# A change to a kernel

A Trainium2 kernel in Tile. Each change is traced through the code before it is run; then its result is given, and at the end why.

## The inputs

From the reference program:

~~~python
D_MODEL = 1024
BATCH = 1
SEQ = 1024
DEPTH = 1
GDN_HEADS = 4
GDN_DK = 128
GDN_DV = 128
GDN_CONV = 4
GDN_CHUNK = 64
NSA_HEADS = 8
NSA_KV_HEADS = 2
NSA_DH = 64
CMP_BLOCK = 32
CMP_STRIDE = 16
CMP_HIDDEN = 256
SEL_BLOCK = 64
SEL_TOPK = 16
SEL_Q_BLOCK = 64
WINDOW = 512
WIN_Q_BLOCK = 128
FORCE_SCORE = 1e9
D_FF = 2816
FFN_CONV = 3
DN_ALPHA = (2 * DEPTH) ** 0.25
DN_BETA = (8 * DEPTH) ** -0.25
LN_EPS = 1e-5
RMS_EPS = 1e-6
GDN_QK = GDN_HEADS * GDN_DK
GDN_VW = GDN_HEADS * GDN_DV
NSA_QW = NSA_HEADS * NSA_DH
NSA_KVW = NSA_KV_HEADS * NSA_DH
IN_SIZES = (GDN_QK, GDN_QK, GDN_VW, GDN_VW, GDN_HEADS, GDN_HEADS,
            NSA_QW, NSA_KVW, NSA_KVW, NSA_KVW, NSA_KVW, NSA_KVW, NSA_KVW, 3 * NSA_HEADS,
            2 * D_MODEL)
D_IN = sum(IN_SIZES)
IN_SPLIT = [int(v) for v in np.cumsum(IN_SIZES)[:-1]]
kernel_name = "hybrid_gdn_nsa_convffn_deepnorm"
~~~

## The kernel

This version passes the check below. Parts that the changes do not touch are left out, as marked.

~~~python
import functools
import math
from contextlib import ExitStack
import concourse.bass as bass
import concourse.tile as tile
from concourse import mybir
from concourse.masks import make_identity
from concourse._compat import with_exitstack
F32 = mybir.dt.float32
F32R = mybir.dt.float32r
BF = mybir.dt.bfloat16
I32 = mybir.dt.int32
AF = mybir.ActivationFunctionType
OP = mybir.AluOpType
AX = mybir.AxisListType
T = 1024
D = 1024
NT = T // 128
KT = D // 128
NFF = 2816 // 128
MS = {mybir.EngineType.PE}
LNLAG = 3
CY = 12
CGB = 3
LF1, LF2 = (6, 7), (5, 6, 7)
WO2 = 1
Y0 = 4
WOS = [4, 5, 6, 7, 8, 9, 10, 11]
UNITS = [(t, g) for t in (1, 2, 3, 4, 5, 6, 7, 0) for g in range(2)]
PRE = [0.0, 0.04, 0.07, 0.1, 0.14, 0.2] + [0.72 + 0.05 * i for i in range(8)]
SCAN = [1.13 + 0.085 * i for i in range(8)] + [1.81, 1.86, 1.92]
def PLAN(z, M, QKV, F):
    return [[F(z, 1)] + M(3), QKV(1) + M(1), [F(z, 2)] + M(2), QKV(2) + M(1),
            [F(z, 3)] + M(2), QKV(3), M(3), M(3), M(1)]
HS = (slice(0, 512), slice(512, 1024))
ALPHA = 2.0 ** 0.25
BIG = 1e30
C_GQ, C_GK, C_GV, C_Z, C_BA, C_NQ = 0, 512, 1024, 1536, 2048, 2056
C_KC, C_VC, C_KS, C_VS, C_KW, C_VW, C_MIX = 2568, 2696, 2824, 2952, 3080, 3208, 3360
@with_exitstack
def hybrid_block_kernel(ctx: ExitStack, tc: tile.TileContext, x, w_in, gdn_conv_w, gdn_a_log,
                        gdn_dt_bias, gdn_norm_w, cmp_pos_k, cmp_w1_k, cmp_w2_k, cmp_pos_v,
                        cmp_w1_v, cmp_w2_v, w_branch_gdn, w_branch_nsa, w_out, ln1_g, ln1_b,
                        w_up, ffn_conv_w, w_down, ln2_g, ln2_b, out):
    nc = tc.nc
    PE, V, A, G = nc.tensor, nc.vector, nc.scalar, nc.gpsimd
    x2 = x[0]
    out2 = out[0]
    w_in, w_up, w_down, w_out = w_in[0], w_up[0], w_down[0], w_out[0]
    w_a, w_b = w_branch_gdn[0], w_branch_nsa[0]
    const = ctx.enter_context(tc.tile_pool(name="const", bufs=1))
    stream = ctx.enter_context(tc.tile_pool(name="stream", bufs=3))
    small = ctx.enter_context(tc.tile_pool(name="small", bufs=2))
    S6 = ctx.enter_context(tc.tile_pool(name="s6", bufs=6))
    psb = ctx.enter_context(tc.tile_pool(name="psb", bufs=2, space=bass.MemoryType.PSUM))
    pss = ctx.enter_context(tc.tile_pool(name="pss", bufs=4, space=bass.MemoryType.PSUM))
    dram = ctx.enter_context(tc.tile_pool(name="dram", bufs=1, space=bass.MemoryType.DRAM))
    def big():
        return psb.tile([128, 1024], F32, name="big", tag="big")
    def sm():
        return pss.tile([128, 512], F32, name="sm", tag="sm")
    def wtile():
        return stream.tile([128, 1024], F32, name="w", tag="w")
    def htile(tag):
        return stream.tile([128, 1024], F32R, name=tag, tag=tag)
    def split(w, n=1024):
        wh, wl = htile("wh"), htile("wl")
        A.activation(wh[:, :n], w[:, :n], AF.Copy)
        G.tensor_tensor(wl[:, :n], w[:, :n], wh[:, :n].bitcast(F32), op=OP.subtract)
        return wh, wl
    def load_cols(w, c0, nk, n=128):
        t = wtile()
        nc.sync.dma_start(t[:, :nk * n].rearrange("p (k c) -> p k c", c=n),
                          w.rearrange("(k p) c -> p k c", p=128)[:, :, c0:c0 + n])
        return t
    def mm(o, a, b, start=True, stop=True):
        PE.matmul(o, a, b, start=start, stop=stop, skip_group_check=True)
    ident = const.tile([128, 128], F32, name="ident")
    make_identity(nc, ident)
    identr = const.tile([128, 128], F32R, name="identr")
    V.tensor_copy(identr, ident)
    xT = {}
    for hf in range(2):
        for p in "hl":
            xT[p, hf] = S6.tile([128, KT, 512], F32R, name=f"xT{p}{hf}", tag="s")
    def row_bcast(src, n, name, pool=const, tag=None):
        t = pool.tile([128, n], F32, name=name, tag=tag or name)
        nc.sync.dma_start(t, bass.AP(tensor=src.tensor, offset=src.offset, ap=[[0, 128], [1, n]]))
        return t
    def asel(o, i, pattern, op, fill, base, cm):
        G.affine_select(out=o, in_=i, pattern=pattern, compare_op=op, fill=fill, base=base,
                        channel_multiplier=cm)
    ones = const.tile([128, 128], F32, name="ones")
    V.memset(ones, 1.0)
    gmask_cm = ctx.enter_context(ExitStack())
    gmask = gmask_cm.enter_context(tc.tile_pool(name="gmask", bufs=1))
    xin_cm = ctx.enter_context(ExitStack())
    xin = xin_cm.enter_context(tc.tile_pool(name="xin", bufs=1))
    zero = xin.tile([128, 128], F32, name="zero")
    V.memset(zero, 0.0)
    xi = [xin.tile([128, D], F32, name=f"x{tt}") for tt in range(NT)]
    vS = S6.tile([128, NT, 2, 4, 64], F32R, name="vS", tag="s")
    sp = gmask.tile([128, NT, 32], F32, name="sp")
    def load_x(tt):
        nc.sync.dma_start(xi[tt], x2[tt * 128:(tt + 1) * 128, :])
    for tt in range(2):
# ... lines 107 to 115 left out
        wh, wl = split(w, nk * 288)
        for k in range(nk):
            vw.append((wh[:, k * 288:(k + 1) * 288], wl[:, k * 288:(k + 1) * 288]))
    for tt in range(2, NT):
        load_x(tt)
    def turn_x(tt):
        ps = big()
        for k in range(KT):
            PE.transpose(ps[:, k * 128:(k + 1) * 128], xi[tt][:, k * 128:(k + 1) * 128], ident)
        psv = ps.rearrange("p (k c) -> p k c", k=KT)
        hf, o = tt // 4, (tt % 4) * 128
        A.activation(xT["h", hf][:, :, o:o + 128], psv, AF.Copy)
        V.tensor_tensor(xT["l", hf][:, :, o:o + 128], psv,
                        xT["h", hf][:, :, o:o + 128].bitcast(F32), op=OP.subtract)
    def v_group(tt):
        hf, o = tt // 4, (tt % 4) * 128
        ps = sm()[:, :288]
# ... lines 133 to 137 left out
        pv = ps[:, :256].rearrange("p (b g d) -> p b g d", b=2, g=2)
# ... lines 139 to 142 left out
    with tc.manual_schedule(engines=MS):
        turn_x(0)
        for tt in range(NT):
# ... lines 146 to 148 left out
    triu = gmask.tile([128, 128], F32, name="triu")
    asel(triu, ones, [[1, 128]], OP.is_ge, 0.0, 0, -1)
    mdt = gmask.tile([128, 128], BF, name="mdt")
    asel(mdt, zero[:, :128], [[1, 128]], OP.is_ge, -BIG, 0, -1)
    mds = gmask.tile([128, 128], BF, name="mds")
    asel(mds, zero[:, :128], [[-1, 128]], OP.is_ge, BIG, -1, 1)
    levm = {}
    for b in (16, 32, 64):
        m = gmask.tile([128, 128], BF, name=f"lev{b}")
# ... lines 158 to 164 left out
    eye = gmask.tile([32, 16, 16], F32, name="eye")
# ... lines 166 to 168 left out
    zimg = [dram.tile([4, 16512], F32, name=f"zimg{i}") for i in range(2)]
    aimg = [dram.tile([4, 16512], F32, name=f"aimg{i}") for i in range(2)]
    def full_image(img):
        return bass.AP(tensor=img.tensor, offset=img.offset, ap=[[128, 128], [16512, 4], [1, 128]])
    def diag_blocks(img):
        return bass.AP(tensor=img.tensor, offset=img.offset, ap=[[2064, 32], [128, 16], [1, 16]])
    zz = xin.tile([128, 512], F32, name="zz")
# ... lines 176 to 178 left out
    def chan_cols(src, taps, tiles, name):
        st = xin.tile([128, 1024], F32, name="st", tag="st", bufs=2)[:tiles, :taps * 128].rearrange("p (k c) -> p k c", k=taps)
        nc.sync.dma_start(st, src.rearrange("k (j p) -> j k p", p=128))
        o = const.tile([128, taps, tiles], F32, name=name)
        ps = sm()
        for k in range(taps):
            PE.transpose(ps[:, k * tiles:(k + 1) * tiles], st[:, k, :], ident[:tiles, :tiles])
        V.tensor_copy(o, ps[:, :taps * tiles].rearrange("p (k j) -> p k j", k=taps))
        return o
    gcw = chan_cols(gdn_conv_w[0], 4, 12, "gcw")
    fcw = chan_cols(ffn_conv_w[0], 3, 2 * NFF, "fcw")
    nrw = chan_cols(gdn_norm_w, 1, 1, "nrw")
    nwh = const.tile([128, 1], F32, name="nwh")
    V.tensor_scalar(nwh, nrw[:, 0, :], 0.5, None, op0=OP.mult)
    def pos_cols(src, name):
        st = xin.tile([128, 1024], F32, name="st", tag="st", bufs=2)[:32, :128].rearrange("l (u d) -> l u d", u=2)
        nc.sync.dma_start(st, bass.AP(tensor=src.tensor, offset=src.offset,
                                      ap=[[64, 32], [0, 2], [1, 64]]))
        ps = sm()
        PE.transpose(ps[:, :32], st.rearrange("l u d -> l (u d)"), ident[:32, :32])
        o = const.tile([128, 32], F32, name=name)
        V.tensor_copy(o, ps[:, :32])
        return o
    peT = {"k": pos_cols(cmp_pos_k, "pek"), "v": pos_cols(cmp_pos_v, "pev")}
    def ctile(name, shape):
        return const.tile([128] + shape, F32, name=name)
    gates = ctile("gates", [NT, 24])
    A.activation(gates, sp[:, :, 0:24], AF.Tanh, scale=0.5)
    V.tensor_scalar(gates, gates, 0.5, 0.5, op0=OP.mult, op1=OP.add)
    beta = ctile("beta", [NT, 4])
    A.activation(beta, sp[:, :, 24:28], AF.Tanh, scale=0.5)
    V.tensor_scalar(beta, beta, 0.5, 0.5, op0=OP.mult, op1=OP.add)
# ... lines 211 to 215 left out
    s1 = ctile("s1", [NT, 4])
    s2 = ctile("s2", [NT, 4])
    s3 = ctile("s3", [NT, 4])
    A.activation(s0, av, AF.Abs)
    A.activation(s0, s0, AF.Exp, scale=-1.0)
    V.tensor_scalar(s1, s0, 1.0, None, op0=OP.add)
# ... lines 222 to 224 left out
    V.tensor_tensor(s2, s2, s3, op=OP.mult)
    V.tensor_scalar(s1, s1, 1.0, None, op0=OP.is_equal)
    V.tensor_tensor(s2, s2, s1, op=OP.add)
    V.tensor_tensor(s2, s2, s0, op=OP.mult)
    V.tensor_scalar(av, av, 0.0, None, op0=OP.max)
    V.tensor_tensor(s2, s2, av, op=OP.add)
# ... lines 231 to 238 left out
    ps = sm()
# ... lines 240 to 242 left out
    ps = sm()
# ... lines 244 to 246 left out
    V.tensor_tensor(egd, plv, gc, op=OP.subtract)
    A.activation(egd, egd, AF.Exp)
    A.activation(egc, gc, AF.Exp)
    mhalf = const.tile([128, 1], F32, name="mhalf")
    V.memset(mhalf, -0.5)
    def rsqrt(o, i, n):
        G.tensor_tensor(o, i, mhalf.to_broadcast([128, n]), op=OP.pow)
    def half(ps, hf):
        return ps[hf] if isinstance(ps, tuple) else ps[:, HS[hf]]
    def chan_gen(ps, ws, xs):
        nk = len(ws)
        for hf in range(2):
# ... lines 259 to 264 left out
        for hf in range(2):
            for k in range(nk):
                mm(half(ps, hf), ws[k][1], xs["h", hf][:, k, :], False, k == nk - 1)
                yield
    def chan_mm(ps, ws, xs):
        for _ in chan_gen(ps, ws, xs):
            pass
    def ktiles(wh, wl, k0=0, k1=KT):
        return [(wh[:, k * 128:(k + 1) * 128], wl[:, k * 128:(k + 1) * 128]) for k in range(k0, k1)]
    def proj_gen(c0, use, halves=False):
        ws = ktiles(*split(load_cols(w_in, c0, KT)))
        ps = (sm(), sm()) if halves else big()
        yield from chan_gen(ps, ws, xT)
        use(ps)
    xin_cm.close()
    gA = S6.tile([128, 4, T], F32, name="gA", tag="s")
    sig = [dram.tile([128, T], F32, name=f"sig{j}") for j in range(16)]
    gd = tc.tile_pool(name="gdn", bufs=2)
    with gd as gp:
        def th_():
            return gp.tile([128, 512], F32, name="th", tag="th", bufs=3)
        def g5(tag, bufs=2):
            return gp.tile([128, 4, 128], F32, name=tag, tag=tag, bufs=bufs)
        def bc(col):
            return col[:, :, None].to_broadcast([128, 4, 128])
        def v4(ps):
            return ps.rearrange("p (c i) -> p c i", c=4)
        def z_gen(j):
            def use(ps):
                for hs in HS:
                    th = th_()
                    A.activation(th, ps[:, hs], AF.Tanh, scale=0.5)
                    V.scalar_tensor_tensor(gA[:, j, hs], th, 1.0, ps[:, hs], op0=OP.add, op1=OP.mult)
                    V.tensor_scalar(gA[:, j, hs], gA[:, j, hs], nwh, None, op0=OP.mult)
            return proj_gen(C_Z + j * 128, use)
        acts = {}
        def act_gen(i, h):
            j = 4 * i + h
            def use(ps):
                acc = gp.tile([128, T], F32, name="sil", tag="sil", bufs=4)
                for hs in HS:
                    A.activation(acc[:, hs], ps[:, hs], AF.Copy, scale=gcw[:, 3, j:j + 1])
                    for s in (1, 2, 3):
                        a, b = max(hs.start, s), hs.stop
                        V.scalar_tensor_tensor(acc[:, a:b], ps[:, a - s:b - s], gcw[:, 3 - s, j:j + 1],
                                               acc[:, a:b], op0=OP.mult, op1=OP.add)
                    th = th_()
                    A.activation(th, acc[:, hs], AF.Tanh, scale=0.5)
                    V.scalar_tensor_tensor(acc[:, hs], th, 1.0, acc[:, hs], op0=OP.add, op1=OP.mult)
                acts[i, h] = acc
            return proj_gen((C_GQ, C_GK, C_GV)[i] + h * 128, use)
        def mix_gen(j):
            def use(ps):
                for hs in HS:
                    th = th_()
                    A.activation(th, ps[:, hs], AF.Tanh, scale=0.5)
                    V.tensor_scalar(th, th, 0.5, 0.5, op0=OP.mult, op1=OP.add)
                    nc.sync.dma_start(sig[j][:, hs], th)
            return proj_gen(C_MIX + j * 128, use)
        csl = [slice(c * 128, (c + 1) * 128) for c in range(4)]
        def pre(h, hf, st):
# ... lines 326 to 328 left out
            ss = small.tile([128, 2, 4], F32, name="ss", tag="ss")
            rr = small.tile([128, 2, 4], F32, name="rr", tag="rr")
            sc = small.tile([128, 4, 4], F32, name="sc", tag="sc")
# ... lines 332 to 374 left out
            AB = gp.tile([32, 16, 16], F32, name="AB", tag="AB", bufs=1)
            nc.sync.dma_start(AB, diag_blocks(ai))
            XB = gp.tile([32, 16, 16], F32, name="XB", tag="XB", bufs=1)
            pr = gp.tile([32, 512], F32, name="pr", tag="pr", bufs=1)
            wb = gp.tile([32, 8, 8], F32, name="wb", tag="wb", bufs=1)
# ... lines 380 to 398 left out
            Z = g5("Z")
            nc.sync.dma_start(Z, full_image(zi))
            X = g5("X")
# ... lines 402 to 432 left out
            for b in (16, 32, 64):
# ... lines 434 to 436 left out
                Y = g5("Y", 1)
# ... lines 438 to 443 left out
                if b < 64:
                    X = g5("X")
# ... lines 446 to 461 left out
        def scan(h, hf, st):
            Z, vb, kc, qk, qd, kd, rr, rq2 = st[hf]
            S = st.get("S")
            o = sm()
            for c in range(4):
# ... lines 467 to 473 left out
                u = gp.tile([128, 128], F32, name="u", tag="u", bufs=2)
# ... lines 475 to 477 left out
                if not lastc:
                    mm(s_ps, kd[:, c, :], u)
                    Sn = gp.tile([128, 128], F32, name="S", tag="S", bufs=2)
# ... lines 481 to 488 left out
                if not lastc:
                    S = Sn
# ... lines 491 to 494 left out
            ms = small.tile([128, 2, 4], F32, name="ms", tag="ms")
# ... lines 496 to 510 left out
        F = functools.partial
        mixes = iter(range(16))
        def M(n):
            return [F(mix_gen, next(mixes)) for _ in range(n)]
        def QKV(h):
            return [F(act_gen, 1, h), F(act_gen, 0, h), F(act_gen, 2, h)]
        with tc.manual_schedule(engines=MS):
# ... lines 518 to 534 left out
                def chain(fills=fills):
                    for f in fills:
                        yield from f()
# ... lines 538 to 547 left out
    S2a = ctx.enter_context(tc.tile_pool(name="s2a", bufs=2))
    S2b_cm = ctx.enter_context(ExitStack())
    S2b = S2b_cm.enter_context(tc.tile_pool(name="s2b", bufs=2))
    cp_cm = ctx.enter_context(ExitStack())
    cp = cp_cm.enter_context(tc.tile_pool(name="cp", bufs=1))
    khc = cp.tile([128, 128], F32R, name="khc")
    klc = cp.tile([128, 128], F32R, name="klc")
    vC = cp.tile([64, 2, 2, 64], F32R, name="vC")
    qS = [S2a.tile([128, 4, T], F32R, name="qS0", tag="s")]
    def q_tile(m, halves=False):
        def use(ps):
            for e in range(2):
                hd = m * 2 + e
                a, b = slice(e * 64, e * 64 + 64), slice(64 - e * 64, 128 - e * 64)
                for hs, p in zip(HS, ps) if halves else ((slice(0, T), ps),):
                    q = qS[hd // 4][:, hd % 4, hs]
                    A.activation(q[a], p[a], AF.Copy, scale=0.125)
                    V.scalar_tensor_tensor(q[b], p[a], 0.125, q[a].bitcast(F32), op0=OP.mult, op1=OP.subtract)
        return proj_gen(C_NQ + m * 128, use, halves)
    def k_tile(b):
        def use(ps):
            for g in range(2):
                a, o = slice(g * 64, g * 64 + 64), slice(64 - g * 64, 128 - g * 64)
                kh, kl = kS[b][:, g, 0, :], kS[b][:, g, 1, :]
                A.activation(kh[a], ps[a], AF.Copy)
                A.activation(kh[o], ps[a], AF.Copy)
                V.tensor_tensor(kl[a], ps[a], kh[a].bitcast(F32), op=OP.subtract)
                V.tensor_copy(kl[o], kl[a].bitcast(F32))
        return proj_gen((C_KS, C_KW)[b], use)
    Cf = S2a.tile([128, 2, 2, 1024], F32, name="Cf", tag="s")
    def comp_a(kind, st):
        CT = S2b.tile([128, 2, 16, 128], F32R, name=f"C{kind}", tag="s")
        st["C"] = CT
        def use(ps):
            pe = peT[kind]
            for a in range(2):
                C = Cf[:, "kv".index(kind), a, :]
# ... lines 585 to 599 left out
    def comp_b(kind, w1, w2, st):
        w2s = cp.tile([128, 2, 64], F32, name="w2s", tag="w2s")
        nc.sync.dma_start(w2s, w2.rearrange("(k p) c -> p k c", p=128))
        hid = sm()[:, :256]
        CT = st["C"]
# ... lines 605 to 620 left out
        t = cp.tile([128, 256], F32, name="ht", tag="c1", bufs=3)
        A.activation(t, hid, AF.Square)
        V.tensor_scalar(t, t, 0.044715, 1.0, op0=OP.mult, op1=OP.add)
        V.tensor_tensor(t, hid, t, op=OP.mult)
        A.activation(t, t, AF.Tanh, scale=math.sqrt(2.0 / math.pi))
        V.scalar_tensor_tensor(t, t, 1.0, hid, op0=OP.add, op1=OP.mult)
        st["t"], st["w2"] = t, w2s
    def comp_c(kind, st):
        t, w2s = st["t"], st["w2"]
        tp = sm()[:, :256]
        for k in range(2):
            PE.transpose(tp[:, k * 128:(k + 1) * 128], t[:, k * 128:(k + 1) * 128], ident)
        hT = cp.tile([128, 256], F32, name="hTc", tag="c1", bufs=3)
        A.activation(hT, tp, AF.Copy, scale=0.5)
        for _ in range(CY):
# ... lines 636 to 655 left out
    def along(main, side, ratio=1):
        for _ in main:
            for _ in range(ratio):
                next(side, None)
        for _ in side:
            pass
    sk, sv = {}, {}
    kS = []
    with tc.manual_schedule(engines=MS):
# ... lines 665 to 667 left out
        def new_k():
            kS.append(S2b.tile([128, 2, 2, T], F32R, name=f"kS{len(kS)}", tag="s"))
        def new_q():
            qS.append(S2a.tile([128, 4, T], F32R, name="qS1", tag="s"))
# ... lines 672 to 681 left out
    am = stream.tile([128, 1024], F32R, name="am", tag="w")
# ... lines 683 to 689 left out
    oB = S6.tile([128, 4, T], F32, name="oB", tag="s")
    rot = [0]
    SCALE = "GGGA"
    def scale(p, r):
        e = SCALE[rot[0] % len(SCALE)]
        rot[0] += 1
        if e == "A":
            A.activation(p, p, AF.Copy, scale=r)
        elif e == "V":
            V.tensor_scalar(p, p, r, None, op0=OP.mult)
        else:
            G.tensor_tensor(p, p, r.to_broadcast([128, p.shape[1]]), op=OP.mult)
    def stats(t, g):
        st = small.tile([128, 3, 3, 4], F32, name="st", tag="st", bufs=3)
        return {"t": t, "g": g, "nm": st[:, 0], "su": st[:, 1], "rr": st[:, 2],
                "gt": gates[:, t, g * 12:g * 12 + 12].rearrange("p (r b) -> p b r", b=3)}
    def norm(s, b):
        V.reciprocal(s["rr"][:, b], s["su"][:, b])
        V.tensor_tensor(s["rr"][:, b], s["rr"][:, b], s["gt"][:, b], op=OP.mult)
    def score_steps(s, b):
        t, g = s["t"], s["g"]
        tq = slice(t * 128, t * 128 + 128)
        lo = max(0, t - 4) if b else 0
        n = (t + 1 - lo) * 128
        P = S6.tile([128, 4, T], F32, name=f"P{b}", tag="s")
# ... lines 715 to 734 left out
        def fin():
            norm(s, b + 1)
            rr = s["rr"][:, b + 1]
            for r in range(4):
                scale(P[:, r, :n], rr[:, r:r + 1])
        return [lambda r0=r0: heads(r0) for r0 in range(0, 4, m)] + [fin]
    def cmp_scores(s):
# ... lines 742 to 749 left out
        V.reduce_max(nm, csv, axis=AX.X, negate=True)
        V.tensor_scalar(nm, nm, 1e29, None, op0=OP.min)
        Pc = cp.tile([128, 4, 64], F32, name="Pc", tag="c1", bufs=3)
# ... lines 753 to 759 left out
    def pv_steps(s, b):
        t, g = s["t"], s["g"]
        def item(P, c0, n, vv, first, last):
            tp = sm()
            for r in range(4):
                PE.transpose(tp[:n, r * 128:(r + 1) * 128], P[:, r, c0:c0 + n], ident)
            ph, pl = htile("wh")[:n, :512], htile("wl")[:n, :512]
            A.activation(ph, tp[:n], AF.Copy)
            V.tensor_tensor(pl, tp[:n], ph.bitcast(F32), op=OP.subtract)
            def prod():
                if first:
                    s["o"] = sm()
                mm(s["o"], vv, ph, first, False)
                mm(s["o"], vv, pl, False, last)
                if last:
                    fin()
# ... lines 776 to 778 left out
        def fin():
            o = s["o"]
            m, e = slice(g * 64, g * 64 + 64), slice(64 - g * 64, 128 - g * 64)
            tmp = wtile()[m, :512]
            A.activation(tmp, o[e], AF.Copy)
            V.tensor_tensor(oB[m, :, t * 128:t * 128 + 128], o[m].rearrange("p (r q) -> p r q", r=4),
                            tmp.rearrange("p (r q) -> p r q", r=4), op=OP.add)
        P, lo = s[b]
# ... lines 787 to 793 left out
    def weave(a, b):
        na, nb = len(a), len(b)
        ib = 0
        for i, f in enumerate(a):
            f()
            while ib < nb and ib * na < (i + 1) * nb:
                b[ib]()
                ib += 1
        for f in b[ib:]:
            f()
    prev = None
    pend = []
    LAG = 2
    with tc.manual_schedule(engines=MS):
# ... lines 808 to 814 left out
        def half_split(src, nm_, pool, engines):
            hi = pool.tile([128, 4, T], F32R, name=f"o{nm_}h", tag="s")
            lo = pool.tile([128, 4, T], F32R, name=f"o{nm_}l", tag="s")
            for hf, hs in enumerate(HS):
                oT[nm_, "h", hf], oT[nm_, "l", hf] = hi[:, :, hs], lo[:, :, hs]
                for k in range(4):
                    if nm_ == "A" and k % 2:
                        V.tensor_copy(hi[:, k, hs], src[:, k, hs])
                    else:
                        A.activation(hi[:, k, hs], src[:, k, hs], AF.Copy)
                    engines[k % len(engines)].tensor_tensor(lo[:, k, hs], src[:, k, hs],
                                                            hi[:, k, hs].bitcast(F32), op=OP.subtract)
        def load_ab(j, get):
            jc = slice(j * 128, j * 128 + 128)
            wh, wl = htile("wh"), htile("wl")
# ... lines 830 to 841 left out
        def branch(j, i):
            ps = big()
            ws = ktiles(*wab[j], i * 4, i * 4 + 4)
            xs = {(p, hf): oT["AB"[i], p, hf] for p in "hl" for hf in range(2)}
            last = (i, j) == (1, KT - 1)
            t = wtile()
            nc.sync.dma_start(t, sig[i * 8 + j])
            sg[i, j] = t
            def use(hs):
                V.tensor_tensor(t[:, hs], ps[:, hs], t[:, hs], op=OP.mult)
                if i == 1:
                    a = sg[0, j]
                    V.tensor_tensor(a[:, hs], a[:, hs], t[:, hs], op=OP.add)
                    for hf in range(2):
                        if HS[hf].start < hs.start or HS[hf].stop > hs.stop:
                            continue
                        mh = mT["h", hf][:, j, :]
                        A.activation(mh, a[:, HS[hf]], AF.Copy)
                        (V if j >= KT - 2 else G).tensor_tensor(mT["l", hf][:, j, :], a[:, HS[hf]],
                                                                mh.bitcast(F32), op=OP.subtract)
            if last:
                for hf in range(2):
                    for k in range(4):
                        o = ps[:, HS[hf]]
                        mm(o, ws[k][0], xs["h", hf][:, k, :], k == 0, False)
                        mm(o, ws[k][0], xs["l", hf][:, k, :], False, False)
                        mm(o, ws[k][1], xs["h", hf][:, k, :], False, k == 3)
                        yield
                    use(HS[hf])
            elif (i, j) == (0, 0):
                for p, q in ((0, "h"), (1, "h"), (0, "l")):
                    for hf in range(2):
                        for k in range(4):
                            mm(ps[:, HS[hf]], ws[k][p], xs[q, hf][:, k, :], (p, q, k) == (0, "h", 0),
                               (p, q, k) == (0, "l", 3))
                            yield
                use(slice(0, T))
            else:
                yield from chan_gen(ps, ws, xs)
                use(slice(0, T))
        half_split(gA, "A", S2a, [V, G])
        load_ab(0, wtile)
        items = pv_steps(prev, 0) + pv_steps(prev, 1)
        y0 = branch(0, 0)
        for it in items:
            for _ in range(Y0):
                next(y0, None)
            it()
        for _ in range(Y0):
# ... lines 891 to 893 left out
        for _ in y0:
            pass
        half_split(oB, "B", S2b, [V, G])
        cp_cm.close()
        mT = {}
        for hf in range(2):
            for p in "hl":
                mT[p, hf] = S6.tile([128, KT, 512], F32R, name=f"mT{p}{hf}", tag="s")
        cg_cm = ctx.enter_context(ExitStack())
        cg = cg_cm.enter_context(tc.tile_pool(name="cg", bufs=CGB))
        wo = {}
        def load_out(nh, k, w):
            if k == 0:
                wo[nh] = [(S6, S2b)[nh].tile([128, KT, 512], F32R, name=f"wo{p}{nh}", tag="s") for p in "hl"]
            n = w.shape[1] // 512
            ks = slice(k, k + n)
            wv = w.rearrange("p (k c) -> p k c", k=n)
            nc.sync.dma_start(wv, w_out.rearrange("(k p) c -> p k c", p=128)[:, ks, HS[nh]])
            A.activation(wo[nh][0][:, ks, :], wv, AF.Copy)
            G.tensor_tensor(wo[nh][1][:, ks, :], wv, wo[nh][0][:, ks, :].bitcast(F32), op=OP.subtract)
        def cgt():
            return cg.tile([128, 512], F32, name="wab", tag="wab")
        for n, (j, i) in enumerate([(1, 0), (0, 1), (1, 1)] + [(j, i) for j in range(2, KT) for i in range(2)]):
            if i == 0:
                load_ab(j, cgt)
            if n in WOS:
                for e in range(WO2):
                    load_out(0, WOS.index(n) * WO2 + e, cgt())
            for _ in branch(j, i):
                pass
        cg_cm.close()
    def layer_norm(h, g, b, fast, done=lambda hs: None):
        bs = small.tile([128, 2, 6], F32, name="bs", tag="bs")
        for i, hs in enumerate(HS):
            V.bn_stats(bs[:, i, :], h[:, hs])
        ag = small.tile([128, 6], F32, name="ag", tag="ag")
        V.bn_aggr(ag[:, 0:2], bs)
        V.tensor_scalar(ag[:, 2:3], ag[:, 1:2], 1e-5, None, op0=OP.add)
        rsqrt(ag[:, 3:4], ag[:, 2:3], 1)
        if fast:
            V.scalar_tensor_tensor(h, h, ag[:, 0:1], g, op0=OP.subtract, op1=OP.mult)
            for hs in HS:
                V.scalar_tensor_tensor(h[:, hs], h[:, hs], ag[:, 3:4], b[:, hs], op0=OP.mult, op1=OP.add)
                done(hs)
        else:
            V.scalar_tensor_tensor(ag[:, 4:5], ag[:, 0:1], -1.0, ag[:, 3:4], op0=OP.mult, op1=OP.mult)
            A.activation(h, h, AF.Identity, scale=ag[:, 3:4], bias=ag[:, 4:5])
            G.tensor_tensor(h, h, g, op=OP.mult)
            V.tensor_tensor(h, h, b, op=OP.add)
            done(slice(0, D))
    hS = [S2a.tile([128, 4, D], F32, name=f"h{i}", tag="s") for i in range(2)]
    for tt in range(NT):
        nc.sync.dma_start(hS[tt // 4][:, tt % 4, :], x2[tt * 128:(tt + 1) * 128, :])
    l1g = row_bcast(ln1_g, D, "l1g", stream, "wh")
    l1b = row_bcast(ln1_b, D, "l1b", stream, "wl")
    hT = {}
    for nh, hs in enumerate(HS):
        if nh == 1:
            for k in range(0, KT, 2):
                load_out(nh, k, wtile())
        who, wlo = wo[nh]
        if nh == 1:
            for hf in range(2):
                for p in "hl":
                    hT[p, hf] = S6.tile([128, KT, 512], F32R, name=f"hT{p}{hf}", tag="s")
        def merge(tt):
            hf, o = tt // 4, (tt % 4) * 128
            ht = hS[hf][:, tt % 4, :]
            ps = sm()
            for k in range(KT):
                mh, ml = mT["h", hf][:, k, o:o + 128], mT["l", hf][:, k, o:o + 128]
                mm(ps, mh, who[:, k, :], k == 0, False)
                mm(ps, mh, wlo[:, k, :], False, False)
                mm(ps, ml, who[:, k, :], False, k == KT - 1)
            V.scalar_tensor_tensor(ht[:, hs], ht[:, hs], ALPHA, ps, op0=OP.mult, op1=OP.add)
        def turn(tt):
            hf, o = tt // 4, (tt % 4) * 128
            ht = hS[hf][:, tt % 4, :]
            for k4 in range(2):
                tp = sm()
                for k in range(4):
                    kk = k4 * 4 + k
                    PE.transpose(tp[:, k * 128:(k + 1) * 128], ht[:, kk * 128:(kk + 1) * 128], ident)
                tv = tp.rearrange("p (k c) -> p k c", k=4)
                hh = hT["h", hf][:, k4 * 4:k4 * 4 + 4, o:o + 128]
                A.activation(hh, tv, AF.Copy)
                V.tensor_tensor(hT["l", hf][:, k4 * 4:k4 * 4 + 4, o:o + 128], tv, hh.bitcast(F32), op=OP.subtract)
        with tc.manual_schedule(engines=MS):
            for tt in range(NT + LNLAG):
                if tt < NT:
                    merge(tt)
                    if nh == 1:
                        layer_norm(hS[tt // 4][:, tt % 4, :], l1g, l1b, tt in LF1)
                if nh == 1 and tt >= LNLAG:
                    turn(tt - LNLAG)
    S2b_cm.close()
    ff = ctx.enter_context(tc.tile_pool(name="ff", bufs=2))
    V.tensor_scalar(fcw[:, :, NFF:], fcw[:, :, NFF:], 0.5, None, op0=OP.mult)
    def up(j):
        wh, wl = split(load_cols(w_up, j * 128, KT))
        ps = big()
        chan_mm(ps, [(wh[:, k * 128:(k + 1) * 128], wl[:, k * 128:(k + 1) * 128]) for k in range(KT)], hT)
        acc = ff.tile([128, T], F32, name="acc", tag="acc", bufs=4)
        A.activation(acc, ps, AF.Copy, scale=fcw[:, 2, j:j + 1])
        for s in (1, 2):
            V.scalar_tensor_tensor(acc[:, s:], ps[:, :T - s], fcw[:, 2 - s, j:j + 1], acc[:, s:],
                                   op0=OP.mult, op1=OP.add)
        return acc
    def glu(f, gT):
        ag, av_ = up(f), up(NFF + f)
        for hs in HS:
            th = ff.tile([128, 512], F32, name="thf", tag="thf")
            A.activation(th, ag[:, hs], AF.Tanh, scale=0.5)
            V.scalar_tensor_tensor(ag[:, hs], th, 1.0, ag[:, hs], op0=OP.add, op1=OP.mult)
            V.tensor_tensor(ag[:, hs], ag[:, hs], av_[:, hs], op=OP.mult)
            A.activation(gT[:, 0, hs], ag[:, hs], AF.Copy)
            G.tensor_tensor(gT[:, 1, hs], ag[:, hs], gT[:, 0, hs].bitcast(F32), op=OP.subtract)
    def load_down(f, late):
        w = wtile()
        nc.sync.dma_start(w, w_down[f * 128:(f + 1) * 128, :])
        if late:
            return split(w)
        wh = ff.tile([128, D], F32R, name="wdh", tag="wdh")
        wl = ff.tile([128, D], F32R, name="wdl", tag="wdl")
        A.activation(wh, w, AF.Copy)
        G.tensor_tensor(wl, w, wh.bitcast(F32), op=OP.subtract)
        return wh, wl
    def down(items, first, last):
        n = len(items)
        for tt in range(NT):
            ht = hS[tt // 4][:, tt % 4, :]
            o = slice(tt * 128, tt * 128 + 128)
            for hs in HS:
                ps = sm()
                for i, (gT, (wh, wl)) in enumerate(items):
                    mm(ps, gT[:, 0, o], wh[:, hs], i == 0, False)
                    mm(ps, gT[:, 0, o], wl[:, hs], False, False)
                    mm(ps, gT[:, 1, o], wh[:, hs], False, i == n - 1)
                if first:
                    V.scalar_tensor_tensor(ht[:, hs], ht[:, hs], ALPHA, ps, op0=OP.mult, op1=OP.add)
                else:
                    V.tensor_tensor(ht[:, hs], ht[:, hs], ps, op=OP.add)
            if last:
                layer_norm(ht, l2[0], l2[1], tt in LF2,
                           lambda hs: nc.sync.dma_start(out2[tt * 128:(tt + 1) * 128, hs], ht[:, hs]))
    items = []
    NG = NFF // 2
    for f2 in range(NG):
        gT = S6.tile([128, 2, 2, T], F32R, name="gT", tag="s")
        last = f2 == NG - 1
        for i in range(2):
            f = f2 * 2 + i
            glu(f, gT[:, i])
            items.append((gT[:, i], load_down(f, last)))
        if last:
            l2 = []
            for n, src in (("l2g", ln2_g), ("l2b", ln2_b)):
                t = ff.tile([128, D], F32, name=n, tag="acc", bufs=4)
                nc.sync.dma_start(t, bass.AP(tensor=src.tensor, offset=src.offset, ap=[[0, 128], [1, D]]))
                l2.append(t)
        if f2 != NG - 2:
            down(items, f2 == 0, last)
            items = []
_INS = ["x", "w_in", "gdn_conv_w", "gdn_a_log", "gdn_dt_bias", "gdn_norm_w", "cmp_pos_k", "cmp_w1_k",
        "cmp_w2_k", "cmp_pos_v", "cmp_w1_v", "cmp_w2_v", "w_branch_gdn", "w_branch_nsa", "w_out",
        "ln1_g", "ln1_b", "w_up", "ffn_conv_w", "w_down", "ln2_g", "ln2_b"]
_OUTS = [((1, 1024, 1024), "float32")]
def kernel(**inputs):
# ... lines 1062 to 1068 left out
    for name in _INS:
        a = _np.ascontiguousarray(inputs[name])
        arrays[f"in_{name}_dram"] = a
        args.append(nc.dram_tensor(f"in_{name}_dram", a.shape, _mybir.dt.from_np(a.dtype), kind="ExternalInput").ap())
    for i, (shape, dtype) in enumerate(_OUTS):
        dt = _mybir.dt.from_np(_np.dtype(dtype))
        args.append(nc.dram_tensor(f"out_{i}_dram", shape, dt, kind="ExternalOutput").ap())
    with _tile.TileContext(nc, schedule_with_timeline_sim=True) as tc:
        hybrid_block_kernel(tc, *args)
    r = _run(nc, [arrays], core_ids=[0])
    return r.results[0]["out_0_dram"]
~~~

## The check

Each version is built for the chip and then run in the instruction-level simulator with its race detector on. The run must end, and the outputs must be finite and agree with the reference within bounds. A version can fail by a data race, a semaphore race, a deadlock, NaN or inf, wrong values, a read of memory that it has not written, or a refusal by the build. The simulator fills memory that was never written with NaN and refuses most reads of bytes that still belong to an earlier tile. Tile gives a tile its slot at its first write; tiles of one tag take their slots in the order in which the code first writes them, while other ready work may be reordered; a deadlock over slots is found when the kernel is built. The race detector takes semaphore waits and drains, with what follows from them, as order. Queue order serves between TensorE's matmuls and transposes, except in the row-tile case below; on another engine it does not order a compute instruction's write after an earlier compute instruction's read, whatever the distance. It also counts as data races, when nothing orders them, two engines on one PSUM bank and 32-partition quadrant, reads included; two matmuls from different row tiles of one tiling mode into one bank and quadrant; and two Pool instructions in which different Q7 cores both read or both write the same 16 partitions, the cores being counted from each operand's start partition. A wait on an engine's compute instruction covers its earlier compute instructions. Most reads of SBUF or PSUM bytes last written under another tensor's name are refused, padding included.

## Change 1, to the kernel above

~~~diff
--- before.py
+++ after.py
@@ -52,8 +52,9 @@
     stream = ctx.enter_context(tc.tile_pool(name="stream", bufs=3))
     small = ctx.enter_context(tc.tile_pool(name="small", bufs=2))
     S6 = ctx.enter_context(tc.tile_pool(name="s6", bufs=6))
-    psb = ctx.enter_context(tc.tile_pool(name="psb", bufs=2, space=bass.MemoryType.PSUM))
-    pss = ctx.enter_context(tc.tile_pool(name="pss", bufs=4, space=bass.MemoryType.PSUM))
+    ps_cm = ctx.enter_context(ExitStack())
+    psb = ps_cm.enter_context(tc.tile_pool(name="psb", bufs=2, space=bass.MemoryType.PSUM))
+    pss = ps_cm.enter_context(tc.tile_pool(name="pss", bufs=4, space=bass.MemoryType.PSUM))
     dram = ctx.enter_context(tc.tile_pool(name="dram", bufs=1, space=bass.MemoryType.DRAM))
     def big():
         return psb.tile([128, 1024], F32, name="big", tag="big")
@@ -922,6 +923,68 @@
             for _ in branch(j, i):
                 pass
         cg_cm.close()
+    ps_cm.close()
+    psq = ctx.enter_context(tc.tile_pool(name="psq", bufs=4, space=bass.MemoryType.PSUM, reuse_waits="tile"))
+    def pq():
+        return psq.tile([128, 1024], F32, name="pq", tag="pq")
+    hres = [dram.tile([128, D], F32, name=f"hres{tt}") for tt in range(NT)]
+    gdr = [dram.tile([128, T], F32, name=f"gdr{f}") for f in range(NFF)]
+    hS = [S2a.tile([128, 4, D], F32, name=f"h{i}", tag="s") for i in range(2)]
+    for tt in range(NT):
+        nc.sync.dma_start(hS[tt // 4][:, tt % 4, :], x2[tt * 128:(tt + 1) * 128, :])
+    l1g = row_bcast(ln1_g, D, "l1g", stream, "wh")
+    l1b = row_bcast(ln1_b, D, "l1b", stream, "wl")
+    V.tensor_scalar(fcw[:, :, NFF:], fcw[:, :, NFF:], 0.5, None, op0=OP.mult)
+    XB = {}
+    def xblock(n, pool):
+        XB[n] = pool.tile([128, 2, 4, 512], F32R, name=f"xb{n}", tag="s")
+    def merge(tt, nh):
+        hf, o = tt // 4, (tt % 4) * 128
+        hs = HS[nh]
+        ht = hS[hf][:, tt % 4, :]
+        who, wlo = wo[nh]
+        ps = pq()[:, :512]
+        for k in range(KT):
+            mh, ml = mT["h", hf][:, k, o:o + 128], mT["l", hf][:, k, o:o + 128]
+            mm(ps, mh, who[:, k, :], k == 0, False)
+            mm(ps, mh, wlo[:, k, :], False, False)
+            mm(ps, ml, who[:, k, :], False, k == KT - 1)
+        V.scalar_tensor_tensor(ht[:, hs], ht[:, hs], ALPHA, ps, op0=OP.mult, op1=OP.add)
+    def turned(tt):
+        ht = hS[tt // 4][:, tt % 4, :]
+        ps = pq()
+        for k in range(KT):
+            PE.transpose(ps[:, k * 128:(k + 1) * 128], ht[:, k * 128:(k + 1) * 128], ident)
+        return [ps[:, hs].rearrange("p (k c) -> p k c", k=4) for hs in HS]
+    def turn_first(tt):
+        o = slice(tt * 128, tt * 128 + 128)
+        for n, pv in zip((1, 2), turned(tt)):
+            hi, lo = XB[n][:, 0, :, o], XB[n][:, 1, :, o]
+            A.activation(hi, pv, AF.Copy)
+            V.tensor_tensor(lo, pv, hi.bitcast(F32), op=OP.subtract)
+    def turn_second(tt):
+        o = slice((tt - 4) * 128, (tt - 4) * 128 + 128)
+        p12, p22 = turned(tt)
+        def part(n, i):
+            return XB[n][:, i, :, o]
+        def tmp():
+            return ff.tile([128, 512], F32, name="tb", tag="tb").rearrange("p (k c) -> p k c", k=4)
+        def halves(n, src, eng):
+            A.activation(part(n, 0), src, AF.Copy)
+            eng.tensor_tensor(part(n, 1), src, part(n, 0).bitcast(F32), op=OP.subtract)
+        t1, t2, t3, t4 = tmp(), tmp(), tmp(), tmp()
+        V.tensor_tensor(t1, p12, part(1, 0).bitcast(F32), op=OP.subtract)
+        V.tensor_tensor(t1, t1, part(1, 1).bitcast(F32), op=OP.subtract)
+        V.tensor_tensor(t2, p22, t1, op=OP.subtract)
+        halves(6, t2, V)
+        A.activation(t3, p12, AF.Copy)
+        V.tensor_tensor(t3, p22, t3, op=OP.subtract)
+        halves(3, p22, V)
+        halves(7, t3, G)
+        G.tensor_tensor(t4, part(2, 0).bitcast(F32), t2, op=OP.subtract)
+        G.tensor_tensor(t4, t4, part(2, 1).bitcast(F32), op=OP.add)
+        halves(5, t1, V)
+        halves(4, t4, G)
     def layer_norm(h, g, b, fast, done=lambda hs: None):
         bs = small.tile([128, 2, 6], F32, name="bs", tag="bs")
         for i, hs in enumerate(HS):
@@ -941,119 +1004,180 @@
             G.tensor_tensor(h, h, g, op=OP.mult)
             V.tensor_tensor(h, h, b, op=OP.add)
             done(slice(0, D))
-    hS = [S2a.tile([128, 4, D], F32, name=f"h{i}", tag="s") for i in range(2)]
-    for tt in range(NT):
-        nc.sync.dma_start(hS[tt // 4][:, tt % 4, :], x2[tt * 128:(tt + 1) * 128, :])
-    l1g = row_bcast(ln1_g, D, "l1g", stream, "wh")
-    l1b = row_bcast(ln1_b, D, "l1b", stream, "wl")
-    hT = {}
-    for nh, hs in enumerate(HS):
-        if nh == 1:
-            for k in range(0, KT, 2):
-                load_out(nh, k, wtile())
-        who, wlo = wo[nh]
-        if nh == 1:
-            for hf in range(2):
-                for p in "hl":
-                    hT[p, hf] = S6.tile([128, KT, 512], F32R, name=f"hT{p}{hf}", tag="s")
-        def merge(tt):
-            hf, o = tt // 4, (tt % 4) * 128
-            ht = hS[hf][:, tt % 4, :]
-            ps = sm()
-            for k in range(KT):
-                mh, ml = mT["h", hf][:, k, o:o + 128], mT["l", hf][:, k, o:o + 128]
-                mm(ps, mh, who[:, k, :], k == 0, False)
-                mm(ps, mh, wlo[:, k, :], False, False)
-                mm(ps, ml, who[:, k, :], False, k == KT - 1)
-            V.scalar_tensor_tensor(ht[:, hs], ht[:, hs], ALPHA, ps, op0=OP.mult, op1=OP.add)
-        def turn(tt):
-            hf, o = tt // 4, (tt % 4) * 128
-            ht = hS[hf][:, tt % 4, :]
-            for k4 in range(2):
-                tp = sm()
-                for k in range(4):
-                    kk = k4 * 4 + k
-                    PE.transpose(tp[:, k * 128:(k + 1) * 128], ht[:, kk * 128:(kk + 1) * 128], ident)
-                tv = tp.rearrange("p (k c) -> p k c", k=4)
-                hh = hT["h", hf][:, k4 * 4:k4 * 4 + 4, o:o + 128]
-                A.activation(hh, tv, AF.Copy)
-                V.tensor_tensor(hT["l", hf][:, k4 * 4:k4 * 4 + 4, o:o + 128], tv, hh.bitcast(F32), op=OP.subtract)
-        with tc.manual_schedule(engines=MS):
-            for tt in range(NT + LNLAG):
-                if tt < NT:
-                    merge(tt)
-                    if nh == 1:
-                        layer_norm(hS[tt // 4][:, tt % 4, :], l1g, l1b, tt in LF1)
-                if nh == 1 and tt >= LNLAG:
-                    turn(tt - LNLAG)
+    with tc.manual_schedule(engines=MS):
+        for tt in range(NT):
+            merge(tt, 0)
+        for k in range(0, KT, 2):
+            load_out(1, k, wtile())
+        for n in (1, 2):
+            xblock(n, S6)
+        for tt in range(NT):
+            merge(tt, 1)
+            layer_norm(hS[tt // 4][:, tt % 4, :], l1g, l1b, tt in LF1,
+                       lambda hs: nc.sync.dma_start(hres[tt][:, hs], hS[tt // 4][:, tt % 4, hs]))
+            if LNLAG <= tt < LNLAG + 4:
+                turn_first(tt - LNLAG)
     S2b_cm.close()
-    ff = ctx.enter_context(tc.tile_pool(name="ff", bufs=2))
-    V.tensor_scalar(fcw[:, :, NFF:], fcw[:, :, NFF:], 0.5, None, op0=OP.mult)
-    def up(j):
-        wh, wl = split(load_cols(w_up, j * 128, KT))
-        ps = big()
-        chan_mm(ps, [(wh[:, k * 128:(k + 1) * 128], wl[:, k * 128:(k + 1) * 128]) for k in range(KT)], hT)
-        acc = ff.tile([128, T], F32, name="acc", tag="acc", bufs=4)
-        A.activation(acc, ps, AF.Copy, scale=fcw[:, 2, j:j + 1])
-        for s in (1, 2):
-            V.scalar_tensor_tensor(acc[:, s:], ps[:, :T - s], fcw[:, 2 - s, j:j + 1], acc[:, s:],
-                                   op0=OP.mult, op1=OP.add)
-        return acc
-    def glu(f, gT):
-        ag, av_ = up(f), up(NFF + f)
-        for hs in HS:
-            th = ff.tile([128, 512], F32, name="thf", tag="thf")
-            A.activation(th, ag[:, hs], AF.Tanh, scale=0.5)
-            V.scalar_tensor_tensor(ag[:, hs], th, 1.0, ag[:, hs], op0=OP.add, op1=OP.mult)
-            V.tensor_tensor(ag[:, hs], ag[:, hs], av_[:, hs], op=OP.mult)
-            A.activation(gT[:, 0, hs], ag[:, hs], AF.Copy)
-            G.tensor_tensor(gT[:, 1, hs], ag[:, hs], gT[:, 0, hs].bitcast(F32), op=OP.subtract)
-    def load_down(f, late):
+    ff_cm = ctx.enter_context(ExitStack())
+    ff = ff_cm.enter_context(tc.tile_pool(name="ff", bufs=2))
+    RING = {1: "wh", 6: "ws", 2: "wl", 7: "ws", 5: "wh", 4: "wl", 3: "ws"}
+    def wblock(n, src, eng):
+        pool = ff if RING[n] == "ws" else stream
+        w = pool.tile([128, 2, 512], F32R, name="wb", tag=RING[n], bufs=4 if pool is ff else 3)
+        A.activation(w[:, 0], src, AF.Copy)
+        eng.tensor_tensor(w[:, 1], src, w[:, 0].bitcast(F32), op=OP.subtract)
+        return w
+    def prep(f):
+        w1, w2 = load_cols(w_up, f * 128, KT), load_cols(w_up, (NFF + f) * 128, KT)
+        a11, a12, a21, a22 = w1[:, HS[0]], w1[:, HS[1]], w2[:, HS[0]], w2[:, HS[1]]
+        def s(a, b, op, eng):
+            o = ff.tile([128, 512], F32, name="sr", tag="sr", bufs=3)
+            eng.tensor_tensor(o, a, b, op=op)
+            return o
+        W = {1: wblock(1, a11, G)}
+        s1 = s(a21, a22, OP.add, G)
+        s2 = s(s1, a11, OP.subtract, V)
+        W[6] = wblock(6, s2, G)
+        W[2] = wblock(2, a12, G)
+        s4 = s(a12, s2, OP.subtract, V)
+        W[5] = wblock(5, s1, G)
+        s3 = s(a11, a21, OP.subtract, V)
+        W[7] = wblock(7, s3, G)
+        W[4] = wblock(4, a22, G)
+        W[3] = wblock(3, s4, V)
+        return W
+    def product(o, w, n, first, last):
+        for k in range(4):
+            ks = slice(k * 128, k * 128 + 128)
+            mm(o, w[:, 0, ks], XB[n][:, 0, k, :], first and k == 0, False)
+            mm(o, w[:, 0, ks], XB[n][:, 1, k, :], False, False)
+        for k in range(4):
+            mm(o, w[:, 1, k * 128:k * 128 + 128], XB[n][:, 0, k, :], False, last and k == 3)
+    def tile_u():
+        return ff.tile([128, 512], F32, name="u", tag="u", bufs=4)
+    class Group:
+        def __init__(self, f):
+            self.f, self.W = f, prep(f)
+        def early(self):
+            self.lo = pq()
+            self.p1()
+        def p1(self):
+            product(self.lo[:, HS[0]], self.W[1], 1, True, False)
+            self.u1 = tile_u()
+            A.activation(self.u1, self.lo[:, HS[0]], AF.Copy)
+        def p2(self):
+            product(self.lo[:, HS[0]], self.W[2], 2, False, True)
+        def p6(self):
+            self.hi = pq()
+            b = self.hi[:, HS[1]]
+            product(b, self.W[6], 6, True, True)
+            self.u2 = tile_u()
+            V.tensor_tensor(self.u2, b, self.u1, op=OP.add)
+        def rest(self):
+            f, W, lo, hi = self.f, self.W, self.lo, self.hi
+            b, c, d = hi[:, HS[1]], hi[:, HS[0]], lo[:, HS[1]]
+            product(c, W[7], 7, True, False)
+            u3 = tile_u()
+            V.tensor_tensor(u3, c, self.u2, op=OP.add)
+            product(d, W[5], 5, True, False)
+            V.tensor_tensor(b, d, u3, op=OP.add)
+            product(c, W[4], 4, False, True)
+            V.tensor_tensor(c, c, u3, op=OP.add)
+            product(d, W[3], 3, False, True)
+            V.tensor_tensor(d, d, self.u2, op=OP.add)
+            ag, av_ = (accs[:, (f % 2) * 2 + i, :] for i in range(2))
+            for acc, ps, j in ((av_, hi, NFF + f), (ag, lo, f)):
+                A.activation(acc, ps, AF.Copy, scale=fcw[:, 2, j:j + 1])
+                for s in (1, 2):
+                    V.scalar_tensor_tensor(acc[:, s:], ps[:, :T - s], fcw[:, 2 - s, j:j + 1], acc[:, s:],
+                                           op0=OP.mult, op1=OP.add)
+            for hs in HS:
+                th = ff.tile([128, 512], F32, name="thf", tag="thf")
+                A.activation(th, ag[:, hs], AF.Tanh, scale=0.5)
+                V.scalar_tensor_tensor(ag[:, hs], th, 1.0, ag[:, hs], op0=OP.add, op1=OP.mult)
+                V.tensor_tensor(ag[:, hs], ag[:, hs], av_[:, hs], op=OP.mult)
+                nc.sync.dma_start(gdr[f][:, hs], ag[:, hs])
+    with tc.manual_schedule(engines=MS):
+        for n in (3, 5, 6, 7):
+            xblock(n, S6)
+        xblock(4, S2a)
+        g0, g1 = Group(0), Group(1)
+        g0.early()
+        turn_second(4)
+        g0.p2()
+        turn_second(5)
+        g1.early()
+        turn_second(6)
+        g1.p2()
+        turn_second(7)
+        accs = S2a.tile([128, 4, T], F32, name="accs", tag="s")
+        g0.p6()
+        cur = g1
+        g0.rest()
+        cur.p6()
+        for f in range(2, NFF + 1):
+            nxt = Group(f) if f < NFF else None
+            cur.rest()
+            if nxt:
+                nxt.early()
+                nxt.p6()
+                nxt.p2()
+            cur = nxt
+    ff_cm.close()
+    fd = ctx.enter_context(tc.tile_pool(name="fd", bufs=2))
+    hR = []
+    for th in range(2):
+        t = S2a.tile([128, 4, D], F32, name=f"hr{th}", tag="s")
+        for i in range(4):
+            nc.sync.dma_start(t[:, i, :], hres[th * 4 + i])
+        hR.append(t)
+    l2 = []
+    for n, src in (("l2g", ln2_g), ("l2b", ln2_b)):
+        t = fd.tile([128, D], F32, name=n, tag=n, bufs=1)
+        nc.sync.dma_start(t, bass.AP(tensor=src.tensor, offset=src.offset, ap=[[0, 128], [1, D]]))
+        l2.append(t)
+    wd = {}
+    def down_load(th, f):
+        if f % 2 == 0:
+            wd["pair"] = S6.tile([128, 2, 2, D], F32R, name="wd", tag="s")
         w = wtile()
         nc.sync.dma_start(w, w_down[f * 128:(f + 1) * 128, :])
-        if late:
-            return split(w)
-        wh = ff.tile([128, D], F32R, name="wdh", tag="wdh")
-        wl = ff.tile([128, D], F32R, name="wdl", tag="wdl")
-        A.activation(wh, w, AF.Copy)
-        G.tensor_tensor(wl, w, wh.bitcast(F32), op=OP.subtract)
-        return wh, wl
-    def down(items, first, last):
-        n = len(items)
-        for tt in range(NT):
-            ht = hS[tt // 4][:, tt % 4, :]
-            o = slice(tt * 128, tt * 128 + 128)
-            for hs in HS:
-                ps = sm()
-                for i, (gT, (wh, wl)) in enumerate(items):
-                    mm(ps, gT[:, 0, o], wh[:, hs], i == 0, False)
-                    mm(ps, gT[:, 0, o], wl[:, hs], False, False)
-                    mm(ps, gT[:, 1, o], wh[:, hs], False, i == n - 1)
-                if first:
-                    V.scalar_tensor_tensor(ht[:, hs], ht[:, hs], ALPHA, ps, op0=OP.mult, op1=OP.add)
-                else:
-                    V.tensor_tensor(ht[:, hs], ht[:, hs], ps, op=OP.add)
-            if last:
-                layer_norm(ht, l2[0], l2[1], tt in LF2,
-                           lambda hs: nc.sync.dma_start(out2[tt * 128:(tt + 1) * 128, hs], ht[:, hs]))
-    items = []
-    NG = NFF // 2
-    for f2 in range(NG):
-        gT = S6.tile([128, 2, 2, T], F32R, name="gT", tag="s")
-        last = f2 == NG - 1
-        for i in range(2):
-            f = f2 * 2 + i
-            glu(f, gT[:, i])
-            items.append((gT[:, i], load_down(f, last)))
-        if last:
-            l2 = []
-            for n, src in (("l2g", ln2_g), ("l2b", ln2_b)):
-                t = ff.tile([128, D], F32, name=n, tag="acc", bufs=4)
-                nc.sync.dma_start(t, bass.AP(tensor=src.tensor, offset=src.offset, ap=[[0, 128], [1, D]]))
-                l2.append(t)
-        if f2 != NG - 2:
-            down(items, f2 == 0, last)
-            items = []
+        o = wd["pair"][:, f % 2]
+        A.activation(o[:, 0], w, AF.Copy)
+        G.tensor_tensor(o[:, 1], w, o[:, 0].bitcast(F32), op=OP.subtract)
+        r = fd.tile([128, 512], F32, name="gr", tag="gr", bufs=4)
+        nc.sync.dma_start(r, gdr[f][:, HS[th]])
+        if f % 5 < 3:
+            g = stream.tile([128, 2, 512], F32R, name="gs", tag=("wh", "wl")[f % 2])
+        else:
+            g = fd.tile([128, 2, 512], F32R, name="gs", tag="gs", bufs=4)
+        A.activation(g[:, 0], r, AF.Copy)
+        V.tensor_tensor(g[:, 1], r, g[:, 0].bitcast(F32), op=OP.subtract)
+        return g, o
+    def down_mm(ps, tt, f, gw):
+        g, w = gw
+        o = slice(tt * 128, tt * 128 + 128)
+        for hs in HS:
+            mm(ps[:, hs], g[:, 0, o], w[:, 0, hs], f == 0, False)
+            mm(ps[:, hs], g[:, 0, o], w[:, 1, hs], False, False)
+            mm(ps[:, hs], g[:, 1, o], w[:, 0, hs], False, f == NFF - 1)
+    KL = 6
+    with tc.manual_schedule(engines=MS):
+        for th in range(2):
+            ps = [pq() for _ in range(4)]
+            for f in range(NFF - KL):
+                gw = down_load(th, f)
+                for tt in range(4):
+                    down_mm(ps[tt], tt, f, gw)
+            late = [(f, down_load(th, f)) for f in range(NFF - KL, NFF)]
+            for tt in range(4):
+                for f, gw in late:
+                    down_mm(ps[tt], tt, f, gw)
+                ht = hR[th][:, tt, :]
+                V.scalar_tensor_tensor(ht, ht, ALPHA, ps[tt], op0=OP.mult, op1=OP.add)
+                t0 = (th * 4 + tt) * 128
+                layer_norm(ht, l2[0], l2[1], th == 1 and tt > 0,
+                           lambda hs: nc.sync.dma_start(out2[t0:t0 + 128, hs], ht[:, hs]))
 _INS = ["x", "w_in", "gdn_conv_w", "gdn_a_log", "gdn_dt_bias", "gdn_norm_w", "cmp_pos_k", "cmp_w1_k",
         "cmp_w2_k", "cmp_pos_v", "cmp_w1_v", "cmp_w2_v", "w_branch_gdn", "w_branch_nsa", "w_out",
         "ln1_g", "ln1_b", "w_up", "ffn_conv_w", "w_down", "ln2_g", "ln2_b"]
~~~

### Trace

1. Hunks in order.
 - PSUM pools `psb` and `pss` move onto `ps_cm`, so they can close early.
 - `ps_cm.close()` is followed by `psq`, four [128,1024] F32 tiles. DRAM tiles `hres` and `gdr` are added. `hS`, `l1g`, `l1b` and the `fcw` halving move earlier. `merge`, `turned`, `turn_first` and `turn_second` build operand blocks `XB[1..7]` (tag "s").
 - The two-pass merge loop is rewritten. `hT`, `up`, `glu` and the old down loop go.
 - A seven-product up projection replaces them (`prep`, `product`, `Group`), with pool `ff` (tags ws, sr, u, thf, tb) and `accs`.
 - A down phase follows, with `fd`, `hR`, `wd` and PSUM sums over all 22 f.

2. PSUM space. Each `pq` tile is 4096 bytes, two banks, and four make 8 banks, the whole of PSUM. The old pools took 2*2 + 4*1 = 8 banks and are closed first, after the branch loop's `with` block has ended. Every matmul output is 512 columns inside one bank: `HS[0]` is the first bank of a tile and `HS[1]` the second. The effect of `reuse_waits="tile"` is the builder's; nothing printed shows it refused.

3. SBUF space. `ff` holds ws 4*4096 = 16384, sr 3*2048 = 6144, u 8192, thf 4096 and tb 4096, in all 38912 bytes. With S6 98304, S2a 32768 and the three stream tags 36864 that is 206848. The passing kernel with `cg` open holds S6 98304, S2a and S2b 65536, stream 36864 and `cg` 3*2048 = 6144: also 206848, beside the same `const` and `small`. So the new peak has already fitted. `fd` is 8192 + 8192 + 16384 = 32768, which is less.

4. Do the slots of tag "s" circulate?
 - In S6, `mT` holds 4 and `wo[0]` holds 2. `XB[1]` and `XB[2]` are first written at tt = 3, after all of `merge(tt, 0)` has freed `wo[0]`.
 - `XB[6]`, `XB[3]`, `XB[7]`, `XB[5]` are first written in `turn_second(4)`, after `merge(7, 1)`, and take the four `mT` slots.
 - `XB[4]` takes `hS[0]`'s slot in S2a; the last readers of `hS[0]` are `turn_first(3)` and the `hres` stores. `accs` is first written in `g0.rest()`, after `turn_second(7)` last reads `hS[1]`.

5. Do four `tmp()` tiles over two tb slots lock? t1 and t2 take both. t3's first write, an ACT copy, must wait for t1. The readers of t1 are t2's subtraction and `halves(5, t1, V)`; none depends on t3, and ACT and DVE are outside `MS`, so they may run ahead. t3 then gets t1's slot. `halves(7, t3, G)` needs only t3 and frees it for t4, and t4 reads t2 and releases it. No cycle forms.

6. Weight rings. Tag wh is written W1(0), W5(0), W1(1), W5(1). W5(1) waits for W1(0), released by `g0.early()`. W1(2) waits for W5(0), released by `g0.rest()`, which precedes it on PE. For middle f, W5(f) takes W1(f-1)'s slot and W1(f) takes W5(f-2)'s, both used earlier in PE order. Tag ws with 4 slots: W7(1) waits for W6(0), consumed by `g0.p6()` before `g1`'s rest. Tag u: the fifth first write, g1.u2, takes g0.u1, already read by `g0.p6`. All advance.

7. PSUM tile order on PE: lo0, turned(4), turned(5), lo1, turned(6), turned(7), hi0, hi1, lo2. The fifth first write, turned(6), reuses turned(4), whose readers are DVE and ACT. At lo2, lo0 and hi0 drain through `rest` of group 0. No PE instruction needs a later PE result.

8. Engine legality. GpSimd is given only SBUF, weight pieces, t2, t3, t4 among it. Reads of p12 and p22 are on ACT and DVE. The Trainium skill's page on PSUM states that a VectorE instruction may take at most one tensor input from PSUM. `tensor_tensor(t3, p22, t3)`, `(b, d, u3)`, `(c, c, u3)` and `(d, d, self.u2)` each have one.

9. Operand algebra. Let A11, A12 be the gate weights by contraction half, A21, A22 the value weights; B11 = XB1, B21 = XB2, B12 = p12, B22 = p22.
 - Weights: s1 = A21+A22, s2 = s1-A11, s3 = A11-A21, s4 = A12-s2.
 - Data: t1 = B12-B11, t2 = B22-t1, t3 = B22-B12, t4 = B21-t2. t4 has the sign such that C21 = U3 + P4.
 - Required: U2 = P1+P6, U3 = U2+P7, C11 = P1+P2, C12 = U2+P5+P3, C22 = U3+P5, C21 = U3+P4 = U2+P7+P4.

10. Do `Group`'s sums give these? `p1` starts lo first half with P1 and u1 copies it; `p2` continues to P1+P2 = C11. `p6` gives u2 = P6+u1 = U2. In `rest`, `product(c, W[7], 7, True, False)` leaves c = P7, and `tensor_tensor(u3, c, self.u2)` makes u3 = U3. d = P5, so `(b, d, u3)` is P5+U3 = C22. Then `product(d, W[3], 3, False, True)` makes d = P5+P3, and adding u2 gives C12. These three hold.

11. C21: `product(c, W[4], 4, False, True)` has `first` False, so every `start` is False. The page on PSUM says such a matmul adds where the written bit is set. P7's products set the bits in that bank; the later starts are in other banks (d is lo's second). So c = P7 + P4. Then `V.tensor_tensor(c, c, u3, op=OP.add)` gives P7+P4+U3 = U2 + 2*P7 + P4. P7 is counted twice.

12. Is the surplus cancelled anywhere? t4's sign affects only P4; u3 already contains P7 by its own line. Numerically, for scalar blocks A11=1, A others 0, B22=1, B others 0: s3=1, t3=1, so P7=1; s2=-1, t2=1, P6=-1; P1=P4=0. C21 must be 0; the code has u2=-1, u3=0, c=1+0+0=1. It is wrong, and by (A11-A21)(B22-B12) in general, as large as the products themselves.

13. Reach: `c` is `hi[:, HS[0]]`, the value half of tokens 0..511, for every f from 0 to 21. It goes through `acc` for av_, the multiplication into ag, `gdr`, and the down sum to `out2`.

14. Remaining places. For th = 0 and 1, the down sum starts at f = 0 and ends at 21 in each bank. Late f 16..21 need three `wd` pairs and at most two g tiles per tag (wh 16, 20; wl 17, 21; gs 18, 19), within the slots. `hres` and `gdr` are written in full before being read back under the same names. The `layer_norm` lambdas are called at once, so tt and t0 are current.

15. Weighing: slots, banks, space and engine rules close. The double count in step 11 is finite and certain on every schedule. The forecast is that the run ends and the first 512 tokens disagree with the reference.

Verdict before the run: it gives wrong values (chance of passing: 4 in 100).

### Result

The version deadlocked.

~~~text
DeadlockException: Deadlock detected!
Tile tb_9800 (needed by I-9807, InstActivation from kernel.py::980) is waiting for a slot of tag 'tb' (without tag= or offset=, a tile's tag is its name) of pool 'ff' (bufs=2); all of that tag's slots are held by tb_9798, tb_9799.
Tile wb_10062 (needed by I-10063, InstActivation from kernel.py::1027) is waiting for a slot of tag 'wl' of pool 'stream' (bufs=3); all of that tag's slots are held by wb_9735, wb_9755, wb_9768.
Tile pq_9876 (needed by I-9877, InstMatmult from kernel.py::957) is waiting for a slot of tag 'pq' (without tag= or offset=, a tile's tag is its name) of pool 'psq' (bufs=4); all of that tag's slots are held by pq_9774, pq_9789, pq_9831, pq_9861.
Tile wb_9765 (needed by I-9766, InstActivation from kernel.py::1027) is waiting for a slot of tag 'ws' of pool 'ff' (bufs=4); all of that tag's slots are held by wb_9719, wb_9732, wb_9738, wb_9752.
Tile w_10194 (needed by I-10195, InstDMACopy from kernel.py::74) is waiting for a slot of tag 'w' (without tag= or offset=, a tile's tag is its name) of pool 'stream' (bufs=3); all of that tag's slots are held by w_10048, w_10050, w_10192.
Tile wb_10067 (needed by I-10068, InstActivation from kernel.py::1027) is waiting for a slot of tag 'wh' of pool 'stream' (bufs=3); all of that tag's slots are held by wb_10052, wb_9727, wb_9760.
Tile sr_10057 (needed by I-10058, InstTensorTensor from kernel.py::1035) is waiting for a slot of tag 'sr' (without tag= or offset=, a tile's tag is its name) of pool 'ff' (bufs=3); all of that tag's slots are held by sr_10055, sr_9758, sr_9763.
If the tiles on a line above must be live at the same time, raise bufs= for their tag or give some of them another tag.
  line 1200, in kernel: with _tile.TileContext(nc, schedule_with_timeline_sim=True) as tc:
~~~

## Trying a fix

The first line names `tb_9800`, `t3` of `turn_second(4)`: its ACT copy I-9807 finds both `tb` slots held by `tb_9798` and `tb_9799`, `t1` and `t2`. `t2` is still needed by `t4`; `t1` by `halves(5, t1, V)`. That call makes the first write to `XB[5]`, which in tag "s" of S6 comes after `XB[7]`, whose first write needs `t3`: a cycle that step 5 missed. The call's place, added by the change, sets it off. The `wb`, `sr`, `w` and `pq_9876` waits, the last for `turned(6)`, follow from the stalled turn. A repair must finish with `t1` before `t3` starts. Moving the call up needs no SBUF, where a third `tb` slot adds 2048 bytes to step 3's peak. Step 11's double P7 is mended too: `c` already holds P7+P4, so it needs `self.u2`.

~~~diff
--- before.py
+++ after.py
@@ -978,4 +978,5 @@
         V.tensor_tensor(t2, p22, t1, op=OP.subtract)
         halves(6, t2, V)
+        halves(5, t1, V)
         A.activation(t3, p12, AF.Copy)
         V.tensor_tensor(t3, p22, t3, op=OP.subtract)
@@ -984,5 +985,4 @@
         G.tensor_tensor(t4, part(2, 0).bitcast(F32), t2, op=OP.subtract)
         G.tensor_tensor(t4, t4, part(2, 1).bitcast(F32), op=OP.add)
-        halves(5, t1, V)
         halves(4, t4, G)
     def layer_norm(h, g, b, fast, done=lambda hs: None):
@@ -1083,5 +1083,5 @@
             V.tensor_tensor(b, d, u3, op=OP.add)
             product(c, W[4], 4, False, True)
-            V.tensor_tensor(c, c, u3, op=OP.add)
+            V.tensor_tensor(c, c, self.u2, op=OP.add)
             product(d, W[3], 3, False, True)
             V.tensor_tensor(d, d, self.u2, op=OP.add)
~~~

The S6 blocks are now first written in the order 6, 5, 3, 7, into the four `mT` slots. `t1` frees its slot for `t3`, `t3` for `t4`, and `t4` reads `t2` last, so the turn completes and `g0.p6` can release W6(0). No bytes are added. C21 becomes P7+P4+U2, as required. What remains is a fault that the deadlock hid, in the down phase or in rounding of the seven products; a pass is more likely. Chance of passing: 77 in 100.

The patched version passed the check.

The pass confirms that the build no longer locks and that the outputs agree with the reference (the patched version was not run on a chip). The moved call cures the cycle. The try's "A repair must finish with `t1` before `t3` starts" is too strict: it holds while all four temporaries share two `tb` slots and `t2` is kept for `t4`, while by the code a third slot would let `t3` start with `t1` still live. No part of the change is given up: t3's copy only waits until `halves(5, t1, V)` has read t1. No run had the `self.u2` line alone or the move alone, so the hunks are not proven separately.

## Why change 1 failed

The deciding rule is the check's: tiles of one tag are first written in code order. A tile's slot is freed only after its last use. Before the change `turn` copied from PSUM straight into `hT`, with no temporaries to free. For the second fault, the page on PSUM in the Trainium skill decides: with `start` False a matmul adds where the bit is set.

The trace in hindsight. Step 5 failed. It asked the right question, then closed it with "none depends on t3" and let ACT and DVE run ahead to `halves(5, t1, V)`. It looked at data operands only, assuming that a reader of t1 brings no slot order of its own. Step 4 had already listed the order: "`XB[6]`, `XB[3]`, `XB[7]`, `XB[5]` are first written in `turn_second(4)`". Joining it to `halves(7, t3, G)` gives the cycle. Being outside `MS` does not lift the order within a tag.

Step 7 correctly placed turned(6) fifth, but its claim that turned(4) drains through DVE and ACT rested on step 5. So did step 6's "All advance" and step 15's "slots, banks, space and engine rules close", and with it the forecast that the run ends: the build stopped on slots, so the verdict named the wrong kind of failure. Step 6's "W1(2) waits for W5(0)" is also false, though harmless: in the message for tag `wh`, `wb_10052`, by its number W1(2), holds a slot while `wb_9727`, W5(0), still holds another, so W1(2) took the slot that W1(1) left after `g1.early()`.

Steps 11 and 12 named a second fault, P7 counted twice. The algebra stands, but no run showed the wrong values: the failing version was never built, and the patched version adds `self.u2` where the failing one adds u3.

To carry over. When temporaries share a tag with fewer slots than tiles, list for each tile that must be freed what its readers write: if a reader is the first write of another tile, in the same tag (as `t4` reading `t2`) or in another (as `XB[5]` reading `t1`), that tag's code order joins the wait and can close a cycle.
